# A change to a kernel

A Trainium2 kernel in raw Bass. Each change is traced through the code before it is run; then its result is given, and at the end why.

## The inputs

From the reference program:

~~~python
D_MODEL = 1024
BATCH = 1
SEQ = 256
DEPTH = 2
N_A = DEPTH // 2
N_B = DEPTH - N_A
N_META = 16
POOL_WINDOWS = (2, 4, 8, 16)
N_POOL_GROUPS = len(POOL_WINDOWS)
POOL_GROUP_DIM = D_MODEL // N_POOL_GROUPS
MAX_WINDOW = max(POOL_WINDOWS)
N_HEADS = 8
QK_NOPE_DIM = 128
QK_ROPE_DIM = 64
V_HEAD_DIM = 128
Q_LORA_RANK = 384
KV_LORA_RANK = 256
ROPE_THETA = 10000.0
ATTN_SCALE = (QK_NOPE_DIM + QK_ROPE_DIM) ** -0.5
Q_BLOCK = 128
N_EXPERT_GROUPS = 4
EXPERTS_PER_GROUP = 8
N_EXPERTS = N_EXPERT_GROUPS * EXPERTS_PER_GROUP
TOP_K_IN_GROUP = 2
D_EXPERT = 256
MOE_GROUP_ROWS = 256
RMS_EPS = 1e-6
NEG_INF = -1e30
D_FF = 2816
NORM_EPS = 1e-6
NSA_HEADS = 8
NSA_KV_HEADS = 2
NSA_GROUP = NSA_HEADS // NSA_KV_HEADS
NSA_HEAD_DIM = 64
CMP_BLOCK = 32
CMP_STRIDE = 16
SEL_BLOCK = 64
SEL_TOPK = 16
WINDOW = 512
FORCE_SCORE = 1e4
SSD_HEADS = 16
SSD_HEAD_DIM = 64
SSD_D_INNER = SSD_HEADS * SSD_HEAD_DIM
SSD_GROUPS = 2
SSD_STATE = 128
SSD_CONV = 4
SSD_CHUNK = 128
SSD_NORM_EPS = 1e-5
def setup_inputs(seed=0):
    out = dict(first_inputs(seed))
    for name, value in second_inputs(seed + 1).items():
        if name != "x":
            out[name + "_2"] = value
    return out
def setup_inputs(seed=0):
    import zlib
    import numpy as np
    out = dict(_drawn_inputs(seed))
    spreads = {}
    factors = {'b_q_norm': 3.362,
     'router_g_bias': 3.202,
     'a_cmp_pe_k_2': 191.128,
     'a_cmp_pe_v_2': 8.0,
     'c_w1_2': 8.0,
     'c_w2_2': 8.0,
     'c_ln_b_2': 5.739,
     'c_k_k_2': 7.438}
    for name, (base, spread) in spreads.items():
        noise = np.random.default_rng([zlib.crc32(name.encode()), seed]).standard_normal(out[name].shape)
        drawn = base * np.exp(spread * noise) if base else spread * noise
        out[name] = __import__('jax').numpy.asarray(drawn.astype(out[name].dtype))
    for name, factor in factors.items():
        out[name] = (out[name] * factor).astype(out[name].dtype)
    return out
~~~

## The kernel

This version passes the check below. Parts that the changes do not touch are left out, as marked.

~~~python
import math
from contextlib import ExitStack
import numpy as np
import concourse.bass as bass
from concourse import mybir
F32 = mybir.dt.float32
F32R = mybir.dt.float32r
ALU = mybir.AluOpType
ACT = mybir.ActivationFunctionType
AX = mybir.AxisListType.X
P = 128
D = 1024
KT = D // P
SEQ = 256
N_META = 16
# ... lines 16 to 33 left out
CAP = 32
# ... lines 35 to 67 left out
C_SINH = C_SLOT + CAP
C_TAIL = C_SINH + L1
C_QUAD = C_TAIL + N_META
C_END = C_QUAD + 4
def constants():
# ... lines 73 to 98 left out
    c[:, C_SLOT:C_SLOT + CAP] = 1 + np.arange(CAP)
    c[:, C_SINH:C_SINH + L1] = np.where(p[:, None] % 64 < 32, -1.0, 1.0) * c[:, C_SIN:C_SIN + L1]
    c[:, C_QUAD:C_QUAD + 4] = p[:, None] // CAP == np.arange(4)[None, :]
# ... lines 102 to 251 left out
        self.sem = nc.alloc_semaphore(name)
# ... lines 253 to 286 left out
        self.slot, self.before, self.turn = [], [], []
# ... lines 288 to 329 left out
class Core:
    def __init__(self, nc, ins):
# ... lines 332 to 337 left out
        self.cst = nc.alloc_sbuf_tensor("cst", [P, C_END], F32)
# ... lines 339 to 343 left out
        self.dve_step, self.act_step = Signal(nc, "dve_step"), Signal(nc, "act_step")
# ... lines 345 to 354 left out
    def fullest(self, engine, count):
        return engine.value_load(count[0:1, 0:1], min_val=0, max_val=L1)
    def con(self, at, n=P):
        return self.cst[:, at:at + n]
# ... lines 359 to 361 left out
def link(eng, signal, instruction):
    instruction.then_inc(*signal.one())
    eng.wait_ge(*signal.now())
# ... lines 365 to 367 left out
        self.name, self.x, self.store, self.T, self.token_tiles, self.by, self.after, self.onto = name, x, store, T, tiles, by, after, onto
# ... lines 369 to 377 left out
        self.K, self.group = K, group
        self.loads = [(g, b) for g in group for b in range(len(g.loads))]
    def run(self, before, banks=8):
        K, nc, S = self.K, self.K.nc, self.K.stream
# ... lines 382 to 447 left out
def pool_mixer(K):
# ... lines 449 to 451 left out
    with ExitStack() as ctx:
# ... lines 453 to 471 left out
        def _(sp):
# ... lines 473 to 479 left out
            sp.dma_start(K.cst[:], I["constants"].rearrange("(p n) -> p n", p=P)).then_inc(*given.dma())
# ... lines 481 to 513 left out
        def _(act):
            eps = K.eps[:, EPS.index(1e-6):EPS.index(1e-6) + 1]
            act.wait_ge(*eps_set.at(2))
            link(act, K.act_step, nc.scalar.activation(st[:, 2, 0:1], eps, ACT.Sqrt))
            act.wait_ge(*tail.at(32))
            for part, (n, x) in enumerate(((N_META, rest[:]), (P, rows[:, 1]))):
                link(act, K.act_step, nc.scalar.activation(junk[0:n, 1], x, ACT.Square, accum_out=st[0:n, 0, 2 - part:3 - part]))
# ... lines 521 to 528 left out
                f = g * gt
                act.wait_ge(*mixed.at(f + 1))
                nc.scalar.activation(pooled[:, f], K.ps[:, f, 0:L1], ACT.Copy, scale=K.col("a_norm", f)).then_inc(*stored_a.one())
        @block.vector
        def _(dve):
            for i, e in enumerate(EPS):
                last = nc.vector.memset(K.eps[:, i:i + 1], e)
            last.then_inc(*eps_set.one())
            nc.vector.memset(st[:, 0], 1.0).then_inc(*eps_set.one())
            dve.wait_ge(*eps_set.at(2))
            dve.wait_ge(*head.at(16))
            link(dve, K.dve_step, nc.vector.tensor_tensor(junk[:, 0], rows[:, 0], rows[:, 0], ALU.mult))
            nc.vector.reduce_sum(st[:, 0, 0:1], junk[:, 0], AX).then_inc(*squared_v.one())
            dve.wait_ge(*rooted.at(1))
            nc.vector.reciprocal(st[:, 2], st[:, 1]).then_inc(*inverse.one())
            dve.wait_ge(*inverse.at(1))
            dve.wait_ge(*S.arrived(band_unit))
            for i in (0, 2):
                n, at, width = parts[i]
                nc.vector.tensor_scalar(scaled_band[0:n, at:at + width], band[0:n, at:at + width], st[0:n, 2, i:i + 1], None, ALU.mult).then_inc(*scaled.one())
            dve.wait_ge(*vec_in.at(16))
            def store(g):
                f = g * gt + 1
                dve.wait_ge(*mixed.at(f + 1))
                nc.vector.tensor_scalar(pooled[:, f], K.ps[:, f, 0:L1], K.col("a_norm", f), None, ALU.mult).then_inc(*stored_v.one())
            def add(g):
                for m in range(g * gt, (g + 1) * gt):
                    dve.wait_ge(*made.at(m + 1))
                    nc.vector.scalar_tensor_tensor(out=K.h[:, m], in0=K.ps[:, m, 0:L1], scalar=K.col("a_scale", m),
                                                   in1=K.h[:, m], op0=ALU.mult, op1=ALU.add)
            for g in range(POOL_G):
                store(g)
                if g == 1:
                    dve.wait_ge(*given.now())
                if g >= 2:
                    add(g - 2)
            add(POOL_G - 2)
            add(POOL_G - 1)
        K.retire("rows_head", "rows_tail", "vec_given", "eps_set", "mixed", "tile_stored_a")
def first_of(dve, K, mask, score, top):
    nc, n = K.nc, mask.shape[2]
    iota = K.con(C_IOTA + 8 - n, n).rearrange("p (a n) -> p a n", a=1).to_broadcast([P, 3, n])
    link(dve, K.dve_step, nc.vector.tensor_tensor(score, mask, iota, ALU.mult))
    link(dve, K.dve_step, nc.vector.reduce_max(top, score, AX))
    link(dve, K.dve_step, nc.vector.tensor_tensor(mask, score, top.to_broadcast([P, 3, n]), ALU.is_equal))
REST = 32 + N_META
def moe(K, layer, gain):
    nc, S = K.nc, K.stream
    with ExitStack() as ctx:
        def sb(name, shape, dt=F32):
            return ctx.enter_context(nc.sbuf_tensor(f"{name}_{layer}", shape, dt))
        gate, pos = sb("gate", [P, 3, N_EXP]), sb("pos", [P, 3, N_EXP])
        count = sb("count", [1, 1], mybir.dt.int32)
        xh, xl, xr = sb("xh", [P, 2, D], F32R), sb("xl", [P, 2, D], F32R), sb("xr", [REST, D], F32R)
        small = sb("small", [P, 3, 64])
        S.extra = sb("w_extra", [P, EXTRA, UNIT])
        counted, placed, priced = K.sig("counted"), K.sig("pos_ready"), K.sig("gates_ready")
        x_taken, xl_made = K.sig("x_taken"), K.sig("xl_made")
        routing = route(K, layer, ctx, gain, small, gate, pos, count, (xh, xl, xr), counted, placed, priced, x_taken, xl_made)
        flat = lambda buf: buf[:].rearrange("p k t -> p (k t)")
        S.borrowed = [(flat(K.sq), routing["squares_read"])]
        gu_done, dn_done = K.sig("experts_gu_done"), K.sig("experts_dn_done")
        gu, dn = {}, {}
        for what, j in MOE_ORDER:
            u = S.take(f"moe_{what}_{layer}", j)
            if what == "gu":
                gu[j] = u
                S.free(u, gu_done.at(j + 1))
            else:
                dn[j] = u
                S.free(u, dn_done.at(j + 1))
        in_slots = experts_in_slots(K, layer, ctx, gate, pos, (xh, xl, xr), placed, x_taken, xl_made, gu, dn, gu_done, dn_done)
        over_all = experts_over_all(K, layer, ctx, small, in_slots["room"], in_slots["first_taken"], gate, priced, gu, dn, gu_done, dn_done)
        block = ctx.enter_context(nc.Block())
        @block.sync
        def _(sp):
            S.advance(sp)
        @block.tensor
        def _(pe):
            routing["tensor"](pe)
# ... lines 609 to 615 stand in the diff
        @block.scalar
        def _(act):
            routing["scalar"](act)
# ... lines 619 to 625 stand in the diff
        @block.vector
        def _(dve):
# ... lines 628 to 634 stand in the diff
        gu_done.given += KT * TURNS
        dn_done.given += 4 * TURNS
        S.extra, S.borrowed = None, []
def route(K, layer, ctx, gain, small, gate, pos, count, x, counted, placed, priced, x_taken, xl_made):
    nc, S_ = K.nc, K.stream
    nr = N_GROUPS + N_EXP
    xh, xl, xr = x
    def sb(name, shape):
        return ctx.enter_context(nc.sbuf_tensor(f"{name}_{layer}", shape, F32))
    unit = S_.take(f"router_{layer}")
    wr = S_.buf(unit)[:, 0:KT * 64].rearrange("p (k n) -> p k n", n=64)
    bias = S_.buf(unit)[:, KT * 64:]
    lg = sb("lg", [P, 3, nr])
    mask = sb("mask", [P, 3, N_EXP])
    logits, biased = K.sig("logits"), K.sig("biased")
    scaled, squared, summed, rooted = K.sig("scaled"), K.sig("squared"), K.sig("summed"), K.sig("rooted")
    sums_out, logits_out, by_tokens, inverse = K.sig("squared_v"), K.sig("made"), K.sig("s_made"), K.sig("inverse")
    ex, exd = K.sig("exp_asked"), K.sig("exp_done")
    x_turned, chosen, found = K.sig("t_made"), K.sig("chosen"), K.sig("placed")
    rest_cleared = K.sig("rest_cleared")
    S_.free(unit, biased.at(1))
    sums, lgT = K.rs[:, 0], K.rs[:, 1]
    AT = 288
    def tensor(pe):
        pe.wait_ge(*S_.arrived(unit))
        for k in range(KT):
            pe.wait_ge(*scaled.at(k + 1))
            g = 64 * (k % 2)
            mm = nc.tensor.matmul(K.ps[g:g + 64, 6, 0:L1], wr[:, k], K.xn[:, k], start=k < 2, stop=k >= KT - 2, tile_position=(0, g))
        mm.then_inc(*logits.one())
        for k in range(KT):
            pe.wait_ge(*squared.at(k + 1))
            g = 32 * (k % 4)
            mm = nc.tensor.matmul(K.ps[g:g + 32, 7, 0:L1], K.con(C_ONE, 32), K.sq[:, k], start=k < 4, stop=k >= KT - 4, tile_position=(0, g))
        mm.then_inc(*summed.one())
        def turn(n):
            half, i = divmod(n, 3)
            t0, tn = Q_TILES_1[i]
            for k in range(4):
                mm = nc.tensor.transpose(K.ps[0:tn, n, k * P:(k + 1) * P], K.xn[:, 4 * half + k, t0:t0 + tn], K.con(C_ID))
            mm.then_inc(*x_turned.one())
        turn(0)
        pe.wait_ge(*sums_out.at(1))
        for i, (t0, tn) in enumerate(Q_TILES_1):
            mm = nc.tensor.matmul(K.ps[0:tn, 7, AT + i:AT + i + 1], sums[:, t0:t0 + tn], K.con(C_QUART, 1), start=True, stop=True)
        mm.then_inc(*by_tokens.one())
        pe.wait_ge(*logits_out.at(1))
        for i, (t0, tn) in enumerate(Q_TILES_1):
            mm = nc.tensor.matmul(K.ps[0:tn, 6, AT + i * nr:AT + (i + 1) * nr], lgT[:, t0:t0 + tn], K.con(C_TWO, nr), start=True, stop=True)
        mm.then_inc(*by_tokens.one())
        for n in range(1, 6):
            turn(n)
        pe.wait_ge(*chosen.at(1))
        for j, (t0, kn_) in enumerate(Q_TILES_1):
            mm = nc.tensor.matmul(K.ps[0:1, 7, 3 * N_EXP:4 * N_EXP], K.cst[0:kn_, C_ONE:C_ONE + 1], mask[0:kn_, j], start=j == 0, stop=j == 2)
        for i in range(3):
            for j in range(i + 1):
                kn_ = Q_TILES_1[j][1]
                before = K.cst[0:kn_, C_TRI:C_TRI + P] if j == i else K.cst[0:kn_, C_ONE:C_ONE + P]
                mm = nc.tensor.matmul(K.ps[:, 7, i * N_EXP:(i + 1) * N_EXP], before, mask[0:kn_, j], start=j == 0, stop=j == i)
        mm.then_inc(*found.one())
    def scalar(act):
        def take(n):
            half, i = divmod(n, 3)
            tn = Q_TILES_1[i][1]
            to = (xh[:, i] if i < 2 else xr[0:N_META])[:, half * 512:(half + 1) * 512]
            act.wait_ge(*x_turned.at(n + 1))
            return nc.scalar.activation(to, K.ps[0:tn, n], ACT.Copy, scale=small[0:tn, i, 21:22])
        for k in range(KT):
            nc.scalar.activation(K.sq[:, k], K.h[:, k], ACT.Square).then_inc(*squared.one())
        act.wait_ge(*summed.at(1))
        nc.scalar.copy(sums, K.ps[:, 7, 0:L1]).then_inc(*sums_out.one())
        act.wait_ge(*by_tokens.at(2))
        eps = EPS.index(1e-6)
        nc.scalar.activation(small[:, 0:2, 20:21].rearrange("p i a -> p (i a)"), K.ps[:, 7, AT:AT + 2], ACT.Sqrt, bias=K.eps[:, eps:eps + 1], scale=1.0 / D)
        nc.scalar.activation(small[0:N_META, 2, 20:21], K.ps[0:N_META, 7, AT + 2:AT + 3], ACT.Sqrt, bias=K.eps[0:N_META, eps:eps + 1],
                             scale=1.0 / D).then_inc(*rooted.one())
        act.wait_ge(*inverse.at(1))
        act.wait_ge(*rest_cleared.at(1))
        for n in range(3):
# ... lines 715 to 723 left out
    def vector(dve, build_first):
        def do(ins):
            link(dve, K.dve_step, ins)
# ... lines 727 to 733 left out
        v.tensor_scalar(xr[:], K.cst[0:REST, 0:D], 0.0, None, ALU.mult).then_inc(*rest_cleared.one())
# ... lines 735 to 765 left out
        def low(half):
# ... lines 767 to 770 left out
            last = v.scalar_tensor_tensor(out=xr[32:REST, at], in0=K.ps[0:N_META, 3 * half + 2], scalar=small[0:N_META, 2, 21:22], in1=xr[0:N_META, at],
# ... lines 772 to 795 left out
def experts_in_slots(K, layer, ctx, gate, pos, x, placed, x_taken, xl_made, gu, dn, gu_done, dn_done):
# ... lines 797 to 801 left out
    sel, selr = sb("sel", [P, 2, 2, P], F32R), sb("sel_rest", [REST, 2, P], F32R)
    of_quad, gate_of = sb("slot_gates", [P, 4]), sb("slot_gate", [P, 2, 1])
# ... lines 804 to 809 left out
    sel_made, gate_ready, x_made, xg_a, xg_v = s("sel"), s("gated"), s("x_made"), s("xg_a"), s("xg_v")
# ... lines 811 to 814 left out
    def tensor(pe, first=False):
        def gather(i, halves):
            pe.wait_ge(sel_made.sem, i + 1)
            for half in halves:
# ... lines 819 to 827 left out
                for k in range(4):
# ... lines 829 to 832 left out
                    mm = nc.tensor.matmul(to, xr[:, f:f + P], selr[:, i % 2], start=False, stop=True)
                mm.then_inc(x_made.sem, 1)
        def turn_gates(i):
            pe.wait_ge(xg_v.sem, min(i + 2, TURNS))
            onehot = [(sel[:, i % 2, t] if t < 2 else selr[0:N_META, i % 2]).bitcast(F32) for t in range(3)]
            for t, (t0, tn) in enumerate(Q_TILES_1):
                nc.tensor.transpose(K.ps[:, 3, t0:t0 + tn], onehot[t], K.cst[0:tn, C_ID:C_ID + tn])
# ... lines 840 to 842 left out
        def gate_up(i, ks):
            for k in ks:
                pe.wait_ge(*S.arrived(gu[KT * i + k]))
                w = S.buf(gu[KT * i + k])
                for j in range(4):
                    R = slice(j * CAP, (j + 1) * CAP)
                    mm = nc.tensor.matmul(K.ps[R, i % 2, :], xg[:, i % 2, k, R], w[:, j * 512:(j + 1) * 512],
                                          start=k == 0, stop=k == KT - 1, tile_position=(0, j * CAP))
                mm.then_inc(gu_done.sem, 1)
        def turn_hidden(i):
            pe.wait_ge(hid_made.sem, i + 1)
            pe.wait_ge(xg_a.sem, min(i + 2, TURNS))
            for m in range(ET):
                mm = nc.tensor.transpose(K.ps[:, 2, m * P:(m + 1) * P], hid[:, i % 2, m * P:(m + 1) * P], K.con(C_ID))
            mm.then_inc(hid_turned.sem, 1)
        def down(i):
            pe.wait_ge(hidT_made.sem, i + 1)
            for half in range(2):
                if i:
                    pe.wait_ge(y_split.sem, 2 * i - 1 + half)
                for k in range(ET):
                    u = dn[4 * i + 2 * half + k]
                    pe.wait_ge(*S.arrived(u))
                    for j in range(4):
                        R = slice(j * CAP, (j + 1) * CAP)
                        mm = nc.tensor.matmul(K.ps[R, 4 + half, :], hidT[:, i % 2, k, R], S.buf(u)[:, j * 512:(j + 1) * 512],
                                              start=k == 0, stop=k == ET - 1, tile_position=(0, j * CAP))
                    mm.then_inc(dn_done.sem, 1)
                if half == 0 and i == TURNS - 1:
                    by_token(i, range(0, 4))
        def by_token(i, ms):
            pe.wait_ge(y_split.sem, 2 * i + 1 + ms[0] // 4)
            pe.wait_ge(spread_taken.sem, i + 1)
            for m in ms:
                if KT * i + m >= 2:
                    pe.wait_ge(added.sem, KT * i + m - 1)
                to, f = K.ps[:, 6 + m % 2, 0:L1], slice(m * P, (m + 1) * P)
                nc.tensor.matmul(to, yt[:, 0, f], spread[:, i % 2], start=True, stop=False)
                nc.tensor.matmul(to, yt[:, 1, f], spread[:, i % 2], start=False, stop=True).then_inc(back.sem, 1)
        if first:
            gather(0, (0,))
            return
        for i in range(TURNS):
            pe.wait_ge(xg_a.sem, i + 1)
            if i:
                pe.wait_ge(xg_v.sem, i + 1)
            gate_up(i, (0, 1))
            if i:
                turn_hidden(i - 1)
            gate_up(i, (2, 3))
            if i:
                down(i - 1)
            else:
                gather(0, (1,))
            if i + 1 < TURNS:
                gather(i + 1, (0,))
            if i == 0:
                pe.wait_ge(xg_v.sem, 1)
            gate_up(i, (4, 5))
            if i + 1 < TURNS:
                gather(i + 1, (1,))
            gate_up(i, (6,))
            turn_gates(i)
            if i:
                by_token(i - 1, range(0, 4))
            gate_up(i, (7,))
            if i:
                by_token(i - 1, range(4, KT))
        turn_hidden(TURNS - 1)
        down(TURNS - 1)
        by_token(TURNS - 1, range(4, KT))
    def scalar(act, first=False):
        def take_x(i):
            act.wait_ge(x_made.sem, 2 * i + 1)
            nc.scalar.copy(xg[:, i % 2, 0:4], K.ps[:, 2].rearrange("p (k s) -> p k s", k=4)).then_inc(xg_a.sem, 1)
        if first:
            take_x(0)
            return
        for i in range(TURNS + 1):
            if i:
                act.wait_ge(*gu_done.at(KT * i))
                nc.scalar.activation(sil[:, (i - 1) % 2], K.ps[:, (i - 1) % 2, 0:D_EXP], ACT.Silu).then_inc(silu_made.sem, 1)
                for half in range(2):
                    act.wait_ge(*dn_done.at(4 * i - 2 + 2 * half))
                    if i >= 2:
                        act.wait_ge(back.sem, KT * (i - 2) + 4 * half + 4)
                    nc.scalar.copy(yt[:, 0, half * 512:(half + 1) * 512], K.ps[:, 4 + half]).then_inc(y_taken.sem, 1)
            if i + 1 < TURNS:
                take_x(i + 1)
            if i < TURNS:
                act.wait_ge(spread_made.sem, i + 1)
                if i >= 2:
                    act.wait_ge(gate_ready.sem, i)
                nc.scalar.copy(of_quad[:], K.ps[:, 3, 288:292])
                nc.scalar.copy(spread[:, i % 2], K.ps[:, 3, 0:L1]).then_inc(spread_taken.sem, 1)
    def vector(dve, first=0):
        v = nc.vector
        slots = lambda ap: ap.rearrange("p (e c) -> p e c", c=CAP)
        column = lambda ap, tn: ap.rearrange("p (e a) -> p e a", a=1).to_broadcast([tn, 4, CAP])
        def choose(i):
            if i >= 2:
                dve.wait_ge(spread_made.sem, i - 1)
            if i < 2:
                link(dve, K.dve_step, v.tensor_scalar(selr[:, i], K.cst[0:REST, 0:P], 0.0, None, ALU.mult))
            for t, (t0, tn) in enumerate(Q_TILES_1):
                iota = K.cst[0:tn, C_SLOT:C_SLOT + CAP].rearrange("p (a c) -> p a c", a=1).to_broadcast([tn, 4, CAP])
                for to in ((sel[:, i % 2, t],) if t < 2 else (selr[0:N_META, i % 2], selr[32:REST, i % 2])):
                    last = v.tensor_tensor(slots(to), iota, column(pos[0:tn, t, 4 * i:4 * i + 4], tn), ALU.is_equal)
            last.then_inc(sel_made.sem, 1)
        def price(i):
            dve.wait_ge(spread_taken.sem, i + 1)
            link(dve, K.dve_step, v.tensor_tensor(of_quad[:], of_quad[:], K.con(C_QUAD, 4), ALU.mult))
            v.reduce_sum(gate_of[:, i % 2], of_quad[:], AX).then_inc(gate_ready.sem, 1)
            dve.wait_ge(gate_ready.sem, i + 1)
        def take_x(i):
            dve.wait_ge(x_made.sem, 2 * i + 2)
            v.tensor_copy(xg[:, i % 2, 4:8], K.ps[:, 3].rearrange("p (k s) -> p k s", k=4)).then_inc(xg_v.sem, 1)
        def split_y(i, half):
            at = slice(half * 512, (half + 1) * 512)
            dve.wait_ge(y_taken.sem, 2 * i + 1 + half)
            v.tensor_tensor(yt[:, 1, at], K.ps[:, 4 + half], yt[:, 0, at], ALU.subtract).then_inc(y_split.sem, 1)
        if first:
            choose(0)
            return
        choose(1)
        take_x(0)
        for i in range(TURNS + 1):
            if i:
                price(i - 1)
                dve.wait_ge(silu_made.sem, i)
                v.scalar_tensor_tensor(out=hid[:, (i - 1) % 2], in0=sil[:, (i - 1) % 2], scalar=gate_of[:, (i - 1) % 2],
                                       in1=K.ps[:, (i - 1) % 2, D_EXP:2 * D_EXP], op0=ALU.mult, op1=ALU.mult).then_inc(hid_made.sem, 1)
                dve.wait_ge(hid_turned.sem, i)
                v.tensor_copy(hidT[:, (i - 1) % 2], K.ps[:, 2, 0:ET * P].rearrange("p (m c) -> p m c", m=ET)).then_inc(hidT_made.sem, 1)
            if i + 1 < TURNS:
                take_x(i + 1)
            if i + 2 < TURNS:
                choose(i + 2)
            if i:
                split_y(i - 1, 0)
                if i < TURNS:
                    split_y(i - 1, 1)
                for m in range(KT):
                    if (i, m) == (TURNS, 4):
                        split_y(i - 1, 1)
                    dve.wait_ge(back.sem, KT * (i - 1) + m + 1)
                    v.tensor_tensor(K.h[:, m], K.h[:, m], K.ps[:, 6 + m % 2, 0:L1], ALU.add).then_inc(added.sem, 1)
    return {"tensor": tensor, "scalar": scalar, "vector": vector, "tensor_first": lambda pe: tensor(pe, True),
            "scalar_first": lambda act: scalar(act, True), "vector_first": lambda dve, i: vector(dve, 1),
            "room": (xg, sil, hid, hidT), "first_taken": xg_a}
def experts_over_all(K, layer, ctx, small, room, first_taken, gate, priced, gu, dn, gu_done, dn_done):
    nc, S = K.nc, K.stream
    ET = D_EXP // P
    def sb(name, shape):
        return ctx.enter_context(nc.sbuf_tensor(f"{name}_{layer}", shape, F32))
    gT = sb("gT", [N_EXP, L1])
    flat = lambda buf: buf[:].rearrange("p a c -> p (a c)") if len(buf.shape) == 3 else buf[:].rearrange("p a k c -> p (a k c)")
    tiles = [flat(buf)[:, n * L1:(n + 1) * L1] for buf in room for n in range(flat(buf).shape[1] // L1)]
    hid, sil = [tiles[ET * j:ET * (j + 1)] for j in range(4)], tiles[4 * ET:5 * ET]
    sg = lambda name: Signal(nc, f"all_{name}_{layer}")
    turned, copied, gate_spread = sg("turned"), sg("copied"), sg("gate_spread")
    gu_made, hid_made, d_made, d_taken = sg("gu_made"), sg("hid_made"), sg("d_made"), sg("d_taken")
    silu_made, gated = sg("silu_made"), sg("gated")
    gate_up_ready = lambda i, j: (gu_made.sem, 3 * i + j + 1) if j < 3 else gu_done.at(KT * (i + 1))
    downs = [(i, half, j, m) for i in range(TURNS) for half in range(2) for j in range(4) for m in range(4)]
    def tensor(pe):
        pe.wait_ge(*priced.at(1))
        pe.wait_ge(first_taken.sem, 1)
        for i, (t0, tn) in enumerate(Q_TILES_1):
            nc.tensor.matmul(K.ps[:, 6, t0:t0 + tn], small[0:tn, i, 21:22].to_broadcast([tn, P]), K.cst[0:tn, C_ID:C_ID + tn], start=True, stop=True)
        for i, (t0, tn) in enumerate(Q_TILES_1):
            mm = nc.tensor.transpose(K.ps[0:N_EXP, 7, t0:t0 + tn], gate[0:tn, i], K.cst[0:tn, C_ID:C_ID + tn])
        mm.then_inc(turned.sem, 1)
        pe.wait_ge(copied.sem, 1)
        def gate_up(i, j):
            e = 4 * i + j
            if e:
                pe.wait_ge(hid_made.sem, ET * e)
            nc.tensor.matmul(K.ps[:, 7, 0:L1], K.cst[0:N_EXP, C_ID + e:C_ID + e + 1].to_broadcast([N_EXP, P]), gT[:],
                             start=True, stop=True).then_inc(gate_spread.sem, 1)
            for k in range(KT):
                pe.wait_ge(*S.arrived(gu[KT * i + k]))
                w = S.buf(gu[KT * i + k])
                for a in range(2):
                    for m in range(ET):
                        at = j * 512 + a * D_EXP + m * P
                        mm = nc.tensor.matmul(K.ps[:, 2 * a + m, 0:L1], w[:, at:at + P], K.xn[:, k], start=k == 0, stop=k == KT - 1)
                if j == 3:
                    mm.then_inc(gu_done.sem, 1)
            if j < 3:
                mm.then_inc(gu_made.sem, 1)
        for n, (i, half, j, m) in enumerate(downs):
            if (half, j, m) == (0, 0, 0):
                for jj in range(4):
                    gate_up(i, jj)
                pe.wait_ge(hid_made.sem, ET * 4 * (i + 1))
            if n >= 3:
# ... lines 1040 to 1177 left out
def mla_heads(K, oT):
# ... lines 1179 to 1185 left out
    with ExitStack() as ctx:
# ... lines 1187 to 1225 left out
        def _(pe):
# ... lines 1227 to 1256 left out
            for k in range(KT):
                pe.wait_ge(*sq_made.at(k + 1))
                mm = nc.tensor.matmul(K.ps[:, 7, 0:L1], K.con(C_ONE), K.sq[:, k], start=k == 0, stop=k == KT - 1)
# ... lines 1260 to 1265 left out
            for k in range(2):
                mm = nc.tensor.matmul(K.ps[:, 6, 0:L1], K.con(C_ONE), lsq[:, k], start=k == 0, stop=k == 1)
# ... lines 1268 to 1270 left out
            nc.tensor.matmul(K.ps[:, 7, 0:L1], K.con(C_ROT), c[:, 2], start=True, stop=True).then_inc(*rot_made.one())
# ... lines 1272 to 1277 left out
            for k in range(3):
                mm = nc.tensor.matmul(K.ps[:, 0, 0:L1], K.con(C_ONE), lsq[:, k], start=k == 0, stop=k == 2)
# ... lines 1280 to 1285 left out
            for u in range(n + 2):
# ... lines 1287 to 1310 left out
                if 1 <= u <= n:
# ... lines 1312 to 1316 left out
                    for j in range(3):
                        cols = P if kind == "head" or j < 2 else N_META
                        mm = nc.tensor.transpose(K.ps[0:cols, 2 + w % 2, j * P:(j + 1) * P], Pr[:, w % 3, j * P:j * P + cols], K.con(C_ID))
# ... lines 1320 to 1392 left out
        def _(dve):
            vv = nc.vector
            do = lambda ins: link(dve, K.dve_step, ins)
            causal = K.cst[:, C_CAUSAL:C_CAUSAL + P]
            cos, sin, sin_by_half = (K.cst[:, at:at + L1] for at in (C_COS, C_SIN, C_SINH))
# ... lines 1398 to 1403 left out
            def rotated(p):
# ... lines 1405 to 1408 left out
                link(dve, fill_dve, vv.tensor_tensor(turn[:], K.ps[:, 6 + (f + 1) % 2, 0:L1], sin_by_half, ALU.mult))
# ... lines 1410 to 1418 left out
            for m in range(3):
                dve.wait_ge(*c_made.at(m + 1))
                link(dve, c_stored, vv.tensor_tensor(c[:, m], K.ps[:, m, 0:L1], rs, ALU.mult))
# ... lines 1422 to 1437 left out
            for u in range(n + 3):
                if u < n:
# ... lines 1440 to 1449 left out
                    else:
                        vv.tensor_scalar(to[:, 0:2 * P], ps[:, 0:2 * P], MLA_SCALE, None, ALU.mult)
                        do(vv.scalar_tensor_tensor(out=to[:, 2 * P:L1], in0=ps[:, 2 * P:L1], scalar=MLA_SCALE, in1=K.con(C_TAIL, N_META),
# ... lines 1453 to 1476 left out
class PostNorm:
    def __init__(self, K, gain, factor, rows_at=4):
        self.K, self.gain, self.grow, self.rows_at = K, gain, factor ** -2, rows_at
# ... lines 1480 to 1490 left out
    def turn(self, pe, t):
        nc, K = self.K.nc, self.K
        pe.wait_ge(*self.scaled_v.at(t + 1))
        pe.wait_ge(*self.scaled_a.at(t + 1))
        for k in range(KT):
            mm = nc.tensor.transpose(self.turned_tile(k)[:, t * P:(t + 1) * P], self.y[:, t, k * P:(k + 1) * P], K.con(C_ID))
            if t == 1 and k % 2 == 1:
                mm.then_inc(*self.turned.one())
    def scalar(self, act):
        nc, K = self.K.nc, self.K
        eps = EPS.index(self.grow * 1e-6)
        for t in range(2):
            act.wait_ge(*self.made.at(t + 1))
            link(act, K.act_step, nc.scalar.activation(self.junk[:, t].rearrange("p (b n) -> p b n", b=2), self.bank(t), ACT.Square, accum_out=self.ss[:, 0, t:t + 1]))
# ... lines 1505 to 1509 left out
        nc, K = self.K.nc, self.K
# ... lines 1511 to 1516 left out
        nc, K = self.K.nc, self.K
# ... lines 1518 to 1522 left out
        self.K, self.post, self.free_at = K, post, post.rows_at
# ... lines 1524 to 1539 left out
class AfterExperts:
    def __init__(self, K):
        self.K, self.free_at = K, 0
# ... lines 1543 to 1549 left out
    def tensor(self, pe):
        K, nc = self.K, self.K.nc
        for k in range(KT):
            pe.wait_ge(*(self.squared_a, self.squared_v)[k % 2].at(k // 2 + 1))
            mm = nc.tensor.matmul(K.ps[:, 7, 0:L1], K.con(C_ONE), K.sq[:, k], start=k == 0, stop=k == KT - 1)
        mm.then_inc(*self.summed.one())
    def scalar(self, act):
        K, nc = self.K, self.K.nc
# ... lines 1558 to 1562 left out
        K, nc = self.K, self.K.nc
# ... lines 1564 to 1568 left out
    def vector_first(self, dve):
        K, nc = self.K, self.K.nc
# ... lines 1571 to 1573 left out
        link(dve, self.inverse, nc.vector.reciprocal(K.rs[:, 1], K.rs[:, 0]))
    def vector(self, dve, k):
        K, nc = self.K, self.K.nc
        nc.vector.scalar_tensor_tensor(out=K.xn[:, k, 0:SEQ], in0=K.h[:, k, N_META:], scalar=K.col("final_norm", k), in1=K.rs[:, 1, N_META:],
                                       op0=ALU.mult, op1=ALU.mult).then_inc(*self.made.one())
class NormAfterPost:
    def __init__(self, K, post, gain, X):
        self.K, self.post, self.gain, self.X = K, post, gain, X
# ... lines 1582 to 1585 left out
    def tensor(self, pe):
        K, nc = self.K, self.K.nc
        self.post.turn(pe, 1)
        for k in range(KT):
            pe.wait_ge(*self.squared.at(k + 1))
            mm = nc.tensor.matmul(self.total(), K.con(C_ONE), self.X[:, k], start=k == 0, stop=k == KT - 1)
        mm.then_inc(*self.summed.one())
    def scalar(self, act):
        K, nc = self.K, self.K.nc
# ... lines 1595 to 1599 left out
    def root(self, dve):
        K, nc = self.K, self.K.nc
# ... lines 1602 to 1605 left out
        link(dve, self.inverse, nc.vector.reciprocal(K.rs[:, 1, 0:SEQ], K.rs[:, 0, 0:SEQ]))
    def make(self, dve, k):
        K, nc = self.K, self.K.nc
# ... lines 1609 to 1614 left out
def ffn(K, name, g_in, g_out, entry):
# ... lines 1616 to 1620 left out
    with ExitStack() as ctx:
# ... lines 1622 to 1650 left out
        def _(pe):
# ... lines 1652 to 1690 left out
            for n, (what, i) in enumerate(FF_ORDER[0:last]):
                if what == "gu":
                    (gate_up(i, n) if n else gate_up_first()).then_inc(*unit_done.one())
                    if n == 1:
                        pe.wait_ge(*summed.at(3))
                        nc.tensor.matmul(total, K.con(C_ONE), sq[:, 0], start=True, stop=True).then_inc(*totalled.one())
# ... lines 1697 to 1765 left out
        def _(dve):
# ... lines 1767 to 1774 left out
            def scale(b):
                dve.wait_ge(*low_copied.at(b + 1))
                nc.vector.tensor_tensor(z[:, b % 2], pair_of(b)[:, :, 0:SEQ], part_low[:], ALU.add).then_inc(*added.one())
                if b == 0:
                    dve.wait_ge(*rooted.at(1))
                    link(dve, K.dve_step, nc.vector.reciprocal(rs, K.rs[:, 0, 0:SEQ]))
# ... lines 1781 to 1810 left out
def nsa_ssd(K, post, gain, post_gain):
# ... lines 1812 to 1815 left out
    with ExitStack() as outer:
# ... lines 1817 to 1832 left out
        def turn(m):
            for j in range(2):
                for t in range(2):
                    at = (2 * m + j) * P
                    mm = nc.tensor.transpose(K.ps[:, m % 4, (2 * j + t) * P:(2 * j + t + 1) * P], joined[:, t, at:at + P], K.con(C_ID))
# ... lines 1838 to 1841 left out
def branches(K, X, qkv, tv, xbc, z, cv, rows, dta, acs, joined):
# ... lines 1843 to 1856 left out
    with ExitStack() as ctx:
# ... lines 1858 to 1890 left out
        M = K.con(C_CMPM, 2 * (N_CMP + 1)).rearrange("p (t n) -> p t n", t=2)[:, :, 0:N_CMP]
# ... lines 1892 to 1896 left out
        def _(pe):
# ... lines 1898 to 1910 left out
            def rotate(i):
                nc.tensor.matmul(K.ps[:, i % 6, 0:SEQ], K.con(C_ROT), qkv[:, rope_in[i]], start=True, stop=True).then_inc(*rot_made.one())
# ... lines 1913 to 1930 left out
            def decay_sums():
                pe.wait_ge(*dta_ready.at(1))
                for t in range(2):
                    nc.tensor.matmul(K.ps[:, 4, t * 16:t * 16 + 16], K.con(C_TRI), dta[:, t], start=True, stop=True)
                nc.tensor.matmul(K.ps[:, 4, 32:48], K.con(C_ONE), dta[:, 0], start=True, stop=True).then_inc(*acs_made.one())
# ... lines 1936 to 1945 left out
            def far_turn():
                pe.wait_ge(*far_ready.at(1))
                for t in range(2):
                    for h in range(8):
                        mm = nc.tensor.transpose(K.ps[0:N_CMP, 2 + 2 * t + h // 4, (h % 4) * P:(h % 4 + 1) * P], pc[:, t, h], K.con(C_ID))
# ... lines 1951 to 1975 left out
            for u in range(n + 2):
# ... lines 1977 to 1988 left out
                if 1 <= u <= n:
# ... lines 1990 to 1993 left out
                    for j in range(3):
                        mm = nc.tensor.transpose(K.ps[:, 2 + w % 2, j * P:(j + 1) * P], Pr[:, w % 3, j * P:(j + 1) * P], K.con(C_ID))
# ... lines 1996 to 2007 left out
        def _(act):
# ... lines 2009 to 2016 left out
            link(act, K.act_step, nc.scalar.activation(soft[:, :, 1], soft[:, :, 1], ACT.Exp))
# ... lines 2018 to 2050 left out
        def _(dve):
            v = nc.vector
            do = lambda ins: link(dve, K.dve_step, ins)
            bc = lambda ap: ap.to_broadcast([P, 8, N_CMP])
            def rotated(i):
# ... lines 2056 to 2058 left out
                do(v.tensor_tensor(rot, K.ps[:, i % 6, 0:SEQ], K.cst[:, C_SIN:C_SIN + SEQ], ALU.mult))
                do(v.tensor_tensor(out, x, K.cst[:, C_COS:C_COS + SEQ], ALU.mult))
# ... lines 2061 to 2087 left out
            v.tensor_scalar(madd[:], M, 1.0, -NEG, ALU.subtract, ALU.mult).then_inc(*K.dve_step.one())
# ... lines 2089 to 2131 left out
            causal = K.cst[:, C_CAUSAL:C_CAUSAL + P]
# ... lines 2133 to 2238 left out
def ssd_chunks(K, cv, z, dt, dta, acs, row, normw, joined):
# ... lines 2240 to 2245 left out
    with ExitStack() as ctx:
# ... lines 2247 to 2266 left out
        def _(pe):
            def turn_x(i):
                for k in range(4):
                    mm = nc.tensor.transpose(K.ps[:, 2 + i, k * P:(k + 1) * P], cv[:, 4 * (i % 2) + k, (i // 2) * P:(i // 2 + 1) * P], K.con(C_ID))
                mm.then_inc(*made.one())
            def decays(u):
# ... lines 2273 to 2275 left out
                for j in range(4):
                    h = g * HG + q * 4 + j
                    mm = nc.tensor.matmul(K.ps[:, u % 2, j * P:(j + 1) * P], dta[:, c, h:h + 1].to_broadcast([P, P]), K.con(C_TRI), start=True, stop=True)
# ... lines 2279 to 2309 left out
            for g in range(SSD_GROUPS):
                mm = nc.tensor.transpose(K.ps[:, 7, g * P:(g + 1) * P], cv[:, 8 + g, 0:P], K.con(C_ID))
# ... lines 2312 to 2323 left out
        def _(act):
# ... lines 2325 to 2327 left out
            def squares(c):
                act.wait_ge(*gated.at(c + 1))
                for g in range(SSD_GROUPS):
                    last = nc.scalar.activation(junk[:], xs[:, c, g * 512:(g + 1) * 512], ACT.Square, accum_out=ms[:, c, g, 0:1])
                    if g < SSD_GROUPS - 1:
                        link(act, K.act_step, last)
# ... lines 2334 to 2340 left out
            link(act, K.act_step, squares(0))
            link(act, K.act_step, squares(1))
            nc.scalar.activation(ms[:, :, :, 1:2], ms[:, :, :, 0:1], ACT.Sqrt, bias=K.eps[:, 1:2], scale=1.0 / (HG * HD)).then_inc(*rooted.one())
        @block.vector
        def _(dve):
            v = nc.vector
            do = lambda ins: link(dve, K.dve_step, ins)
# ... lines 2348 to 2377 left out
            do(v.tensor_tensor(cb[:].rearrange("p c g n -> p (c g) n"), K.ps[:, 6].rearrange("p (x n) -> p x n", x=4),
                               K.con(C_TRI).rearrange("p (a n) -> p a n", a=1).to_broadcast([P, 4, P]), ALU.mult))
# ... lines 2380 to 2421 left out
def rwkv(K, post, gain, post_gain):
# ... lines 2423 to 2425 left out
    with ExitStack() as ctx:
# ... lines 2427 to 2454 left out
        def turn(m):
            at = K.ps[:, m % 4].rearrange("p (a q s t) -> p a s q t", a=2, q=4, s=2)
            for s in range(2):
                for a in range(2):
                    mm = nc.tensor.transpose(at[:, a, s], y[:, 2 * m + s, a * P:(a + 1) * P], K.con(C_ID))
# ... lines 2460 to 2464 left out
def rwkv_factors(K, norm, r, k, sg, a, kk, ar, cl, low, mix_v, mix_r):
# ... lines 2466 to 2471 left out
    with ExitStack() as ctx:
# ... lines 2473 to 2499 left out
        def _(pe):
# ... lines 2501 to 2539 left out
            for t in range(2):
                for f in range(KT):
                    mm = nc.tensor.matmul(K.ps[:, 6, 2 * KT * t + 2 * f:2 * KT * t + 2 * f + 2], ar[:, f, 0, t * P:(t + 1) * P], K.con(C_HSEL, 2),
# ... lines 2543 to 2547 left out
            for f in range(KT):
                for t in range(2):
                    mm = nc.tensor.matmul(K.ps[:, 4 + f // 2, f % 2 * SEQ + t * P:f % 2 * SEQ + (t + 1) * P], ar[:, f, 0, t * P:(t + 1) * P], K.con(C_ID),
# ... lines 2551 to 2555 left out
        def _(act):
# ... lines 2557 to 2584 left out
            link(act, K.act_step, nc.scalar.activation(c1, c1, ACT.Exp, scale=-rate))
# ... lines 2586 to 2593 left out
        def _(dve):
            v_ = nc.vector
            do = lambda ins: link(dve, K.dve_step, ins)
            def receptance(f):
                n = at_tile["r", f]
                dve.wait_ge(*made.at(n + 1))
                link(dve, taken_v, v_.tensor_tensor(ar[:, f, 1], c2[:, f], K.ps[:, n % 4, 0:SEQ], ALU.mult))
# ... lines 2601 to 2668 left out
def rwkv_inverse(K, bt, kt, rk, kend, ar, bp, kp, sc, bon, mix_v, v, kv, turned, nv, room, room2):
    nc, S = K.nc, K.stream
    bend = K.sq[:, :, 0:SEQ]
    with ExitStack() as ctx:
# ... lines 2673 to 2690 left out
        def _(pe):
# ... lines 2692 to 2718 left out
            for n in range(8):
                pe.wait_ge(*masked.at(n % 4 + 1))
                src = (bend, kend)[n // 4]
                for s in range(2):
                    c = 2 * (n % 4) + s
                    for h in range(2):
                        at = s * QW + h * P
                        for q in range(4):
                            mm = nc.tensor.matmul(K.ps[quad(q), n, at:at + P], src[:, 4 * h + q, tok(c)], K.con(C_ID), start=True, stop=True,
# ... lines 2728 to 2730 left out
            for c in range(N_RC):
                for f in range(KT):
                    at = c * 4 + f // 4 * 2
                    mm = nc.tensor.matmul(K.ps[quad(f % 4), 0, at:at + 2], rk[:, f, tok(c)], K.con(C_HSEL, 2), start=True, stop=True,
# ... lines 2735 to 2782 left out
        def _(dve):
            vv = nc.vector
            do = lambda ins: link(dve, K.dve_step, ins)
            do(vv.memset(T[:], 0.0))
            vv.memset(T[:].rearrange("p s t -> p (s t)")[:, 0:RC * RC:RC + 1], 1.0)
            for b in range(4):
                dve.wait_ge(*made.at(b + 1))
                for par in range(2):
                    of_u = K.ps[:, 4 * par + b].rearrange("p (u w j t) -> p u w j t", u=4, w=2, j=2)
                    to_u = sc[:, 8 * b:8 * b + 8].rearrange("p (u r) (w j) t -> p u r w j t", r=2, j=2)[:, :, par]
                    for j in range(2):
                        mask = K.con(C_RWK + j * RC, RC).rearrange("p (a b t) -> p a b t", a=1, b=1).to_broadcast([P, 4, 2, RC])
# ... lines 2795 to 2806 left out
def rwkv_chunks(K, ar, cl, bp, kv, sc, tm, nv, y, room, room2):
    nc = K.nc
    with ExitStack() as ctx:
# ... lines 2810 to 2863 left out
        def _(dve):
            vv = nc.vector
            for c in range(N_RC):
                if c:
                    dve.wait_ge(*as_made.at(c))
                    vv.tensor_tensor(of_g(W), of_par[:, :, :, 0], of_g(nv[0][:, c]), ALU.add).then_inc(*w_ready.one())
                    if c < N_RC - 1:
                        link(dve, K.dve_step, vv.tensor_tensor(Sd[:], S[:], cl[:, :, c:c + 1].to_broadcast([P, KT, HD]), ALU.mult))
                        vv.tensor_tensor(Sd[:], Sd[:], kv[c], ALU.add).then_inc(*K.dve_step.one())
                        carried = K.dve_step.now()
                dve.wait_ge(*sa_made.at(2 * c + 1))
                vv.tensor_copy(SA[:, 0:P], K.ps[:, 2, 0:P]).then_inc(*sa_ready.one())
                if c:
                    dve.wait_ge(*rs_made.at(c))
                    vv.tensor_tensor(of_g(y[:, c]), of_par[:, :, :, 1], of_g(nv[1][:, c]), ALU.add).then_inc(*K.dve_step.one())
                    read = K.dve_step.now()
# ... lines 2880 to 2889 left out
def rwkv_output(K, y, v, low, g, bon, tmp):
    nc, S = K.nc, K.stream
    n = 4 * N_RC
    with ExitStack() as ctx:
# ... lines 2894 to 2944 left out
        def _(dve):
            vv = nc.vector
            do = lambda ins: link(dve, K.dve_step, ins)
# ... lines 2948 to 2971 left out
    K = Core(nc, ins)
# ... lines 2973 to 2999 left out
~~~

## The check

Each version is built for the chip and then run in the instruction-level simulator with its race detector on. The run must end, and the outputs must be finite and agree with the reference within bounds. A version can fail by a data race, a semaphore race, a deadlock, NaN or inf, wrong values, a read of memory that it has not written, or a refusal by the build. The simulator fills memory that was never written with NaN and refuses most reads of bytes that still belong to an earlier tile.

## Change 1, to the kernel above

~~~diff
--- before.py
+++ after.py
@@ -609,7 +609,7 @@
             pe.wait_ge(*counted.at(1))
             fullest = K.fullest(pe, count)
             in_slots["tensor_first"](pe)
-            with pe.If(fullest > CAP):
+            with pe.If(fullest > 0):
                 over_all["tensor"](pe)
             with pe.Else():
                 in_slots["tensor"](pe)
@@ -619,7 +619,7 @@
             act.wait_ge(*counted.at(1))
             fullest = K.fullest(act, count)
             in_slots["scalar_first"](act)
-            with act.If(fullest > CAP):
+            with act.If(fullest > 0):
                 over_all["scalar"](act)
             with act.Else():
                 in_slots["scalar"](act)
@@ -628,7 +628,7 @@
             routing["vector"](dve, in_slots["vector_first"])
             dve.wait_ge(*counted.at(1))
             fullest = K.fullest(dve, count)
-            with dve.If(fullest > CAP):
+            with dve.If(fullest > 0):
                 over_all["vector"](dve)
             with dve.Else():
                 in_slots["vector"](dve)
~~~

### Trace

1. The three hunks, in order.
 - Tensor: `pe.If(fullest > CAP)` becomes `pe.If(fullest > 0)`. This selects `over_all["tensor"]` or `in_slots["tensor"]`, which touch PSUM banks 0 to 7, `gu_done` and `dn_done`.
 - Scalar: the same for `over_all["scalar"]`, over the `room` buffers and PSUM.
 - Vector: the same for `over_all["vector"]`, over `K.h`, the `room` buffers and possibly `K.dve_step`.

2. Do the engines agree on the branch? All three wait on `counted.at(1)` and load `count[0:1, 0:1]` with range 0 to `L1`. Routed tokens make the fullest expert at least 1, so all three take the dense branch. A mixed choice does not arise. Both branches were already built, so no shape, space or operand changes.

3. Is the prefix safe in front of the dense branch? Tensor runs `gather(0, (0,))`, which raises `x_made` to 1. Scalar runs `take_x(0)`, which waits for 1, copies bank 2 to `xg[:, 0, 0:4]` and raises `xg_a` to 1. The dense tensor code waits `first_taken.sem` at 1, and that is `xg_a`. Bank 2 and the first part of `xg` are therefore finished with before dense `gate_up` writes bank 2 or `hid` reuses `xg`.

4. Do the borrowed tiles fit? `xg` holds 2·8·128 = 2048 columns, giving 7 tiles of 272. `sil`, with two halves of `D_EXP` = 256, gives 1; `hid` and `hidT`, at 512 columns each, give 1 each. That is 10. Dense needs 4·`ET` = 8 for `hid` and `ET` = 2 for `sil`, so 10 is exact and no index overruns.

5. Bank reuse in dense `gate_up`. At e=0 it follows `copied` at 1. Bank 7 then takes the gate row and banks 0 to 3 the gate and up products. At e=1 it waits `hid_made` at 2, at e=16 at 32, and at e=31 at 62. Each value matches two hidden tiles per expert. The readers' own lines are left out, so only the tensor side of this handshake is established.

6. Weight release. `gu_done` rises only when `j == 3`, once per `k`: 8 per turn and 64 over eight turns. This agrees with `gu_done.given += KT * TURNS`. Eight gate units stay held through four experts, which asks more of the stream than the slot path does. `MOE_ORDER`, the slot count and the allocator are left out; `S.extra` and `S.borrowed` add room. No circular wait can be shown from the printed lines.

7. Do shared counters come out equal on either branch? `x_made`, `xg_a` and the other signals that the two expert functions make for themselves are used by raw `.sem` and absolute counts. `K.dve_step` is different: in the slot branch `choose(1)` makes one `link`, and `price` makes one for each of eight turns, so nine increments. `link` takes `signal.one()` and then waits for `signal.now()`, and later code such as `ffn` links on the same signal. If the dense vector branch supplied no matching increments, later waits would stand nine too high and would hang.

8. Testing that suspicion: the dense branch is traced ahead of `in_slots["vector"]`. If the data takes the slot branch before the change, dense may not advance the builder's count, since the slot waits would then be unreachable; it would have to supply raw increments. If the data already takes the dense branch, the counter is already consistent there. The dense vector body lies in lines left out, so a missing increment is not established. This stays the main open risk.

9. Data at dense use. The gate and up products read `K.xn`, which also feeds the router. The dense path spreads `small[0:tn, i, 21:22]` over bank 6, and this is the same inverse norm that routing uses as its scale. `gate` is transposed only after `priced.at(1)`. The printed inputs therefore describe the same expert sum over every token, with no capacity limit, so finite matching values are expected.

10. Weighing. The change forces a complete alternative calculation, consistently on three engines. Its prefix is ordered by `pe.wait_ge(first_taken.sem, 1)`, its tile total is exact and its printed weight counts match. The riskiest matter is the `K.dve_step` balance of step 7, which would end in a hang; stream capacity is next. Neither fault is shown by the printed lines. The riskiest new access is the reuse of `xg` and bank 2, closed by that `first_taken` wait. The forecast is a pass, with a considerable chance of deadlock.

Verdict before the run: it passes the check (chance of passing: 57 in 100).

### Result

The version deadlocked.

~~~text
DeadlockException: Deadlock detected!
simulate(): machine quiescent with 53 timeline(s) still parked — deadlock:
  core 0 I-5840: parked on SemWait { wait: SyncWait { sync_type: semaphore, id: 178, ant_name: Some("q_made"), wait_mode: sem_ge_imm, wait_value: Some(2), wait_reg: None }, receive_overhead_ns: 0 }
  core 0 I-5921: parked on SemWait { wait: SyncWait { sync_type: semaphore, id: 172, ant_name: Some("csq_made"), wait_mode: sem_ge_imm, wait_value: Some(1), wait_reg: None }, receive_overhead_ns: 29 }
  core 0 I-6311: parked on SemWait { wait: SyncWait { sync_type: semaphore, id: 173, ant_name: Some("lat_summed"), wait_mode: sem_ge_imm, wait_value: Some(1), wait_reg: None }, receive_overhead_ns: 8 }
[cut]
~~~

## Trying a fix

Step 7 names the likely fault: nine `K.dve_step` increments are absent from dense. The printed waits, `csq_made` at 1, `lat_summed` at 1 and `q_made` at 2, lie past the experts, as a stalled Vector would leave them. The list is cut, so Vector's wait is inferred.

~~~diff
--- before.py
+++ after.py
@@ -631,4 +631,6 @@
             with dve.If(fullest > 0):
                 over_all["vector"](dve)
+                for n in range(1 + TURNS):
+                    nc.vector.memset(pos[:, 0, n:n + 1], 0.0).then_inc(*(K.dve_step.sem, 1))
             with dve.Else():
                 in_slots["vector"](dve)
~~~

Nine raw increments equal the one link of `choose(1)` plus eight of `price`, without advancing the builder's count twice. The dense branch does not receive `pos`, and the nine columns are distinct, so no write meets another; the next Vector link counts them all. The remaining risks are increments already supplied in left-out dense lines, which would make nine too many, and a second fault behind the hang. The balance favours a pass moderately. Chance of passing: 66 in 100.

The patched version passed the check.

The patch differs only by these nine increments, so their absence caused the hang. The pass fits the guess that the left-out dense body supplies none of them; that body is not printed, so the figure of none stays inferred. The patch cures the hang and keeps the dense route; it was not run on a chip. It adds nine writes to `pos` that exist only to count. The figure `1 + TURNS` must be kept in step with the links of `choose` and `price` by hand. The slot arm was not exercised.

## Why change 1 failed

The rule comes from the code: `link` advances the builder's count for both arms while the machine runs one, so whichever arm runs must raise a signal that later waits count by as much as the builder's count was advanced over the branch. The edit alters the choice only for a fullest count from 1 to `CAP`. Since the kernel passed before it and hung after it, the run took the slot arm before, where the nine happen. The fault in the dense arm was there already: the unchanged kernel would meet it whenever an expert receives more than `CAP` tokens. A chip would hang as well; the Trainium skill's page on debugging hangs lists an unsatisfiable set of semaphore waits as a usual cause.

The trace in hindsight. Step 7 found the mechanism and counted nine correctly. Step 8 then let it go, and step 10 forecast a pass, on the chance that raw compensating increments existed in the dense branch.

No printed line supports that. `link(dve, K.dve_step, ...)` advances the shared count, whereas the signals that the two expert functions make for themselves use raw `.sem` with absolute values. For raw increments on shared signals the code corrects the count openly: `gu_done.given += KT * TURNS` and `dn_done.given += 4 * TURNS`. That alone could not settle the matter, since raw increments that matched the slot links would need no such correction. The run of the patched version does: with nine added, the later waits are met.

Step 8's remark that a dense baseline would already be consistent covered only a case in which the edit changes nothing.

Step 6's stream doubt did not decide the case: the patched version keeps the dense route and the same weight releases.

To carry over. When a change sends execution down another arm of a runtime branch, count each arm's increments on signals that outlive it. A build-time count that includes an arm not taken makes later waits unreachable, unless the arm that is taken raises the signal by as much.
